# A change to a kernel

A Trainium2 kernel in raw Bass. Each change is traced through the code before it is run; then its result is given, and at the end why.

## The inputs

From the reference program:

~~~python
D_MODEL = 1024
BATCH = 1
SEQ = 512
DEPTH = 1
D_MIX = D_MODEL
D_A = D_MIX // 2
D_B = D_MIX - D_A
HEAD_A = 64
G_A = D_A // HEAD_A
HEAD_B = 64
H_B = D_B // HEAD_B
CHUNK = 128
DECAY_RANK = 64
ICLR_RANK = 64
LN_EPS = 1e-5
GN_EPS = 64e-5
ALPHA = (2 * DEPTH) ** 0.25
BETA = (8 * DEPTH) ** -0.25
N_COLS_A = 3 * D_A
N_COLS_B = 4 * D_B + DECAY_RANK + ICLR_RANK
N_COLS = N_COLS_A + N_COLS_B
DEPTH_2 = 2
N_MIXERS = 2
N_MLA = (DEPTH_2 + 1) // 2
N_HGRN = DEPTH_2 // 2
MLA_HEADS = 8
MLA_Q_LORA = 512
MLA_KV_LORA = 256
MLA_NOPE = 128
MLA_ROPE = 64
MLA_V = 128
ROPE_BASE = 10000.0
ATTN_BLOCK = 128
HGRN_HEADS = 8
HGRN_DK = D_MODEL // HGRN_HEADS
HGRN_DV = D_MODEL // HGRN_HEADS
HGRN_CHUNK = 32
D_FF = 4 * D_MODEL
EPS = 1e-6
_drawn_inputs = setup_inputs
def setup_inputs(seed=0):
    out = dict(first_inputs(seed))
    for name, value in second_inputs(seed + 1).items():
        if name != "x":
            out[name + "_2"] = value
    return out
def setup_inputs(seed=0):
    import zlib
    import numpy as np
    out = dict(_drawn_inputs(seed))
    spreads = {}
    factors = {'ln_v_g': 7.281,
     'ln_v_b': 28.845,
     'gn_g': 4.516,
     'gn_b': 3.895,
     'hgrn_lb_logits_2': 8.0,
     'b_spatial': 3.641}
    for name, (base, spread) in spreads.items():
        noise = np.random.default_rng([zlib.crc32(name.encode()), seed]).standard_normal(out[name].shape)
        drawn = base * np.exp(spread * noise) if base else spread * noise
        out[name] = __import__('jax').numpy.asarray(drawn.astype(out[name].dtype))
    for name, factor in factors.items():
        out[name] = (out[name] * factor).astype(out[name].dtype)
    return out
~~~

## The kernel

This version passes the check below. Parts that the changes do not touch are left out, as marked.

~~~python
from contextlib import ExitStack
import numpy as np
import concourse.bass as bass
from concourse import mybir
F32 = mybir.dt.float32
F32R = mybir.dt.float32r
I32 = mybir.dt.int32
ALU = mybir.AluOpType
ACT = mybir.ActivationFunctionType
AX = mybir.AxisListType.X
P = 128
def block_kernel(nc, x, c, w_ada, b_ada, w_in, mu_b, ln_v_g, ln_v_b, w_spatial, b_spatial, w0, w_up, a0, a_up,
# ... lines 13 to 15 left out
    T, D = x.shape[1], x.shape[2]
    KT = D // P
    TT = T // P
# ... lines 19 to 25 left out
    NQ = FF // D
    HEADS = 8
    NOPE, ROPE = 128, 64
    QL = mla_q_norm.shape[1] // P
    KVL = mla_kv_norm.shape[1] // P
# ... lines 31 to 37 left out
    with ctx:
# ... lines 39 to 41 left out
        def at(name, kb, shape, dt=F32):
            placed[name] = nc.alloc_sbuf_tensor_at(name, shape, dt, offset=base + int(kb * 1024))
            return placed[name]
        def sem(name):
            return ctx.enter_context(nc.semaphore(name))
        WR = at("w_raw", 0, [P, 2, 8, P])
        WH = at("w_high", 8, [P, 2, 8, P], F32R)
        WL = at("w_low", 16, [P, 2, 8, P], F32R)
        XH = at("resid", 24, [P, KT, T])
        AH = at("act_high", 40, [P, KT, T], F32R)
        AL = at("act_low", 56, [P, KT, T], F32R)
        M = at("mix_out", 72, [P, KT, T])
        HH = at("hid_high", 88, [P, KT, T], F32R)
        HL = at("hid_low", 104, [P, KT, T], F32R)
        TMP = [at(f"tmp{n}", 120 + 2 * n, [P, T]) for n in range(6)]
        R1 = at("rstd_a", 132, [P, T])
        R2 = at("rstd_b", 134, [P, T])
# ... lines 59 to 63 left out
        MOD = at("mod", 140.25, [P, 24])
        SMALL = at("small", 140.375, [P, 96])
        CST = at("consts", 140.75, [P, 8])
# ... lines 67 to 103 left out
        S = at("state", 113.25, [P, JA, CH])
# ... lines 105 to 126 left out
        CQ = at("latents", 141, [P, QL + KVL, T])
        CQH = at("latents_high", 153, [P, QL + KVL, T], F32R)
        CQL = at("latents_low", 165, [P, QL + KVL, T], F32R)
        R3 = at("rstd_kv", 187, [P, T])
# ... lines 131 to 136 left out
        PRB = [at(f"probs{n}", (187, 189, 149, 151)[n], [P, T]) for n in range(TT)]
        PT = at("probs_t", 191, [P, 2, TT, P])
        COS = at("cos", 195, [P, T])
# ... lines 140 to 146 stand in the diff
        KG = at("hg_k", 145, [P, T])
        BG = at("hg_b", 147, [P, T])
# ... lines 149 to 174 left out
        LNSQ = at("ln_squares", 88, [P, KT, T])
        BON = at("bonus", 120, [P, JA, T])
        SQP = at("sq_prep", 120, [P, JA, T])
        FC = at("inv_freq_sb", 205, [P, 1])
# ... lines 179 to 184 left out
        PB = [ctx.enter_context(nc.psum_tensor(f"bank{n}", [P, 512], F32)) for n in range(8)]
# ... lines 186 to 219 left out
        V0 = N0 + 5 * HEADS // 2
        F0 = V0 + KT
        G0 = F0 + 2 * KT * NQ
        W0 = G0 + 4 * HEADS
        E0 = W0 + KT
        NJ = E0 + 2 * KT * NQ
        USE = {"in": 0, "out": 1, "mla": 2, "mla_o": 3, 0: 4, 1: 6, "hgrn_o": 8, 2: 9}
        HALF = [slice(0, T // 2), slice(T // 2, T)]
        HALF_T = TT // 2
# ... lines 229 to 234 stand in the diff
            if c == c0 + KT - 1:
                return WHZ, WLZ
            if c == c0 + KT:
                return WHY, WLY
            s = (c + 1) % 2 if c in (c0 + KT + 1, c0 + KT + 2) else c % 2
            return WH[:, s], WL[:, s]
# ... lines 241 to 246 left out
        pos_loaded = sem("pos_loaded")
        ada_loaded = [sem("ada_loaded0"), sem("ada_loaded1")]
        w_loaded = [sem("w_loaded0"), sem("w_loaded1")]
        w_hi, w_lo = sem("w_hi"), sem("w_lo")
        job_done = sem("job_done")
        act_hi, act_lo = sem("act_hi"), sem("act_lo")
# ... lines 253 to 257 left out
        free = {n: sem("free_" + n) for n in ("a", "b", "o", "mi", "h", "mo", "f0", "g", "go", "f1")}
# ... lines 259 to 279 left out
        ln_pe, ln_dve, ln_act = sem("ln_pe"), sem("ln_dve"), sem("ln_act")
        nm_dve, nm_pe, nm_act, nm_sq = sem("nm_dve"), sem("nm_pe"), sem("nm_act"), sem("nm_sq")
        rp_ang, rp_sin = sem("rp_ang"), sem("rp_sin")
# ... lines 283 to 290 left out
        nm_dev, pre_sq, gained = sem("nm_dev"), sem("pre_sq"), sem("gained")
        f_up, f_dn = [sem("free_up0"), sem("free_up1")], [sem("free_dn0"), sem("free_dn1")]
        g_vt, g_vc = sem("g_vt"), sem("g_vc")
        g_sig, g_gate, g_f, g_ln, g_diff, g_exp, g_ops, g_sc, g_at, g_kt, g_inc, g_st, g_out, g_sq, g_ss, g_sd, g_fin = (
            sem("g_" + n) for n in ("sig", "gate", "f", "ln", "diff", "exp", "ops", "sc", "at", "kt", "inc", "st", "out",
# ... lines 296 to 310 left out
        def loads(c):
            return c // 2 + 1 + sum(1 for d in DOUBLE if d <= c and d % 2 == c % 2)
# ... lines 313 to 317 left out
        def add_tile_squares(engine, use, src=M):
# ... lines 319 to 325 left out
        GLN, BLN = MOD[:, 0:KT], MOD[:, KT:2 * KT]
        LAT_BANK = (PB[1], PB[0], PB[4], PB[5], PB[1], PB[0])
        LAT = [QL + k for k in range(KVL)] + list(range(QL))
        RQ, RQS, RQN = (SMALL[:, 32 + TT * n:32 + TT * (n + 1)] for n in range(3))
# ... lines 330 to 354 left out
        def _(sp):
# ... lines 356 to 424 left out
        def _(gp):
# ... lines 426 to 466 left out
                             pattern=[[0, NH], [-1, P]], channel_multiplier=1).then_inc(wsp_masked, 1)
            def low(c0, r=0, kt=8, m=P):
                gp.wait_ge(w_hi, c0 + 1 + r)
# ... lines 470 to 476 stand in the diff
                        .then_inc(act_lo, 1)
            def low_x(c, c0):
                wh, wl = weights(c, c0)
                gp.wait_ge(w_hi, c + 1)
                gp.tensor_tensor(wl[:, :, :], WR[:, c % 2, :, :], wh[:, :, :].bitcast(F32), ALU.subtract)\
                    .then_inc(w_lo, 1)
            def low_half(b, h):
                for k in range(KT):
                    n = (2 * b + h) * KT + k + 1
                    gp.wait_ge(gained, n + KT)
                    gp.wait_ge(act_hi, (USE[b] + h) * KT + k + 1)
                    gp.tensor_tensor(AL[:, k, HALF[h]], M[:, k, HALF[h]], AH[:, k, HALF[h]].bitcast(F32),
                                     ALU.subtract).then_inc(act_lo, 1)
# ... lines 490 to 556 left out
            low(H0 - 1, m=ROPE)
            for g in range(VGRP):
                low(H0 + g)
            low(rope_job(0), kt=QL)
            for n in range(HEADS):
                low(nope_job(n), kt=QL)
                if n and n % 2 == 0:
# ... lines 564 to 576 stand in the diff
            gp.memset(TG[0][:, :], 1.0)
            gp.memset(HRST[:, :], 1.0)
            gp.memset(AT[:, :, :], 0.0)
            low(F0 + 5)
# ... lines 581 to 596 left out
            with gp.Fori(2, HEADS * 2) as i:
                for s in range(2):
                    low(G0 + s, i * 2)
            low_mixer_out(W0)
            boundary(2, W0)
            low_mlp(E0)
            low_x(NJ - 2, NJ - KT)
# ... lines 604 to 628 stand in the diff
                pe.wait_ge(const_ready, 1)
                for signal, n in waits:
                    pe.wait_ge(signal, n)
# ... lines 632 to 655 left out
            def part(c, bank_credit, use, k0, k1, hi=AH, lo=AL):
                if k0 == 0:
                    pe.wait_ge(w_lo, c + 1)
                    pe.wait_ge(*bank_credit)
                for k in range(k0, k1):
                    pe.wait_ge(act_lo, KT * USE[use] + k + 1)
                    for w, a in ((WH, hi), (WH, lo), (WL, hi)):
                        mm = pe.matmul(PB[c % 2][:, :], w[:, c % 2, k, :], a[:, k, :],
                                       start=(k == 0 and w is WH and a is hi), stop=(k == KT - 1 and w is WL))
                if k1 == KT:
                    mm.then_inc(job_done, 1)
# ... lines 667 to 852 left out
            def half_job(c, c0, bank, h, hi, lo, passes, hooks=None, k0=0, k1=KT, first=None, last=None):
                wh, wl = weights(c, c0)
# ... lines 855 to 898 left out
            def head(b, c0, fr, f0, n_act):
                c1 = c0 + KT
                def ready(signal, h):
# ... lines 902 to 921 left out
            def after_head(c0, fr, f0, hook=None):
                c = c0 + KT + 3
                wh, wl = weights(c, c0)
# ... lines 925 to 947 left out
            norms = [0]
# ... lines 949 to 982 left out
            def step(n, o):
# ... lines 984 to 1005 left out
                def nope(k0, k1):
                    c = nope_job(n)
                    if k0 == 0:
                        pe.wait_ge(w_lo, c + 1)
# ... lines 1010 to 1016 left out
                    if k1 == QL:
                        mm.then_inc(job_done, 1)
# ... lines 1019 to 1062 left out
                if n is None:
                    part(V0 + 1, (free["mo"], 2), "mla_o", 2, 4)
                if o is not None:
                    values(3)
            mla_pipeline(step)
            part(V0 + 1, (free["mo"], 2), "mla_o", 4, KT - 1)
            part(V0, (free["mo"], 1), "mla_o", KT - 1, KT)
# ... lines 1070 to 1076 stand in the diff
            tail(0, V0, free["mo"], 0, squares_at(0), AH, AL)
            head(0, V0, free["mo"], 0, squares_at(0))
            def mlp(l, j0, c_before, fr_before, f0_before):
                def up(q, i0):
                    with pe.Fori(i0, KT // 2) as i:
                        for s in range(2):
                            job(j0 + s, q * 2 * KT + i * 2, f_up[l], q * KT + i * 2 + s + 1)
                def down(q, last=False):
                    hold((f_up[l], q * KT + KT + 1))
                    for s in range(2):
                        job(j0 + KT + s, q * 2 * KT, f_dn[l], q * KT + s + 1, hi=HH, lo=HL,
                            ready=(m_hidlo, q * KT + l * NQ * KT) if s == 0 else None)
# ... lines 1089 to 1102 left out
                pe.wait_ge(nm_dve, norms[0])
# ... lines 1104 to 1106 left out
                mm.then_inc(nm_pe, 1)
# ... lines 1108 to 1117 left out
            def hgrn(n, o, second=False):
                if second:
                    pe.wait_ge(w_lo, G0 + 5)
# ... lines 1121 to 1124 left out
                    mm.then_inc(job_done, 1)
# ... lines 1126 to 1188 left out
                mm.then_inc(g_vt, 1)
            hgrn(0, None)
            hgrn(1, 0, second=True)
# ... lines 1192 to 1199 stand in the diff
            mlp(1, E0, W0, free["go"], 0)
            tail(3, NJ - KT, f_dn[1], LAST_DN, squares_at(3), HH, HL)
            def turn_out(h, k0, k1):
                for k in range(k0, k1):
# ... lines 1204 to 1220 left out
        def _(act):
# ... lines 1222 to 1225 left out
            def high(c0, r=0, kt=8, m=P):
                act.wait_ge(w_loaded[c0 % 2], loads(c0) * 16 + r * 8)
                if c0 >= 2:
                    act.wait_ge(job_done, c0 - 1 + r)
                act.activation(WH[:, c0 % 2, 0:kt, 0:m], WR[:, c0 % 2, 0:kt, 0:m], ACT.Copy).then_inc(w_hi, 1)
            for k in range(KT):
                act.wait_ge(x_turned, k + 1)
                act.activation(XH[:, k, :], PB[k % 6][:, :], ACT.Copy).then_inc(x_read, 1)
# ... lines 1234 to 1238 left out
            for k in range(KT):
                act.activation(AH[:, k, :], XH[:, k, :], ACT.Identity, scale=MOD[:, KT + k:KT + k + 1],
                               bias=MOD[:, k:k + 1]).then_inc(act_hi, 1)
            for i in range(3 * JA):
                if i:
                    high(A0 + i + 1)
                act.wait_ge(job_done, A0 + i + 1)
# ... lines 1246 to 1267 left out
            def shifted(n):
                high(B0 + n + 1)
                act.wait_ge(job_done, B0 + n + 1)
# ... lines 1271 to 1305 left out
            def step(k1, s1, k2, s2, k3, s3):
                if k1 is not None:
# ... lines 1308 to 1318 left out
                    act.activation(X1T[:, :, :].rearrange(flat), PB[2][:, 0:JA * CH], ACT.Copy).then_inc(pw_act, 1)
# ... lines 1320 to 1326 left out
                if k1 is not None:
                    act.wait_ge(mv_done, k1 + 1)
                    act.activation(ZS[s1][:, :, :].rearrange(flat), PB[0][:, 0:JA * CH], ACT.Copy).then_inc(mv_read, 1)
                if k1 is not None:
                    act.wait_ge(pw_pe, k1 * 4 + 2)
                    act.activation(X1T[:, :, :].rearrange(flat), PB[2][:, 0:JA * CH], ACT.Copy).then_inc(pw_act, 1)
                if k2 is not None:
                    act.wait_ge(in_pe, k2 * 4 + 3)
                    act.activation(F2[:, :, :].rearrange(flat), PB[5][:, 0:JA * CH], ACT.Copy).then_inc(in_act, 1)
# ... lines 1336 to 1340 left out
                if k1 is not None:
                    act.wait_ge(pw_pe, k1 * 4 + 3)
                    act.activation(X1T[:, :, :].rearrange(flat), PB[2][:, 0:JA * CH], ACT.Copy).then_inc(pw_act, 1)
# ... lines 1344 to 1352 left out
            for k in range(KT):
# ... lines 1354 to 1356 left out
                act.activation(AH[:, k, :], src, ACT.Copy).then_inc(act_hi, 1)
            act.wait_ge(act_lo, 8 * (USE["out"] + 1))
            act.dma_start(PIX[:, :], positions[0].partition_broadcast(P)).then_inc(pos_loaded, 16)
            for h in range(2):
                act.dma_start(FC[h * ROPE:(h + 1) * ROPE, :], inv_freq).then_inc(pos_loaded, 16)
            def square_centred(k):
# ... lines 1363 to 1366 left out
                act.activation(LNSQ[:, k, :], M[:, k, :], ACT.Square).then_inc(ln_sq, 1)
            for k in range(2, 6):
                high(O0 + k)
            for k in range(3):
                square_centred(k)
# ... lines 1372 to 1379 stand in the diff
            high(I0)
# ... lines 1381 to 1386 stand in the diff
            act.activation(PB[5][:, :], R2[:, :], ACT.Exp, scale=-0.5).then_inc(ln_act, 1)
            norms, squares = [0], [0]
            def squares_of(src, n, ready, first):
                for k in range(n):
                    squares[0] += 1
                    if ready is not None:
                        act.wait_ge(ready, first + k)
                    act.wait_ge(nm_sq, squares[0])
                    act.activation(TMP[(squares[0] - 1) % 2][:, :], src[:, k, :], ACT.Square).then_inc(nm_act, 1)
            def rstd_of(n, dst, bank, eps=3):
                norms[0] += 1
                act.wait_ge(nm_pe, norms[0])
                act.activation(dst[:, :], PB[bank][:, :], ACT.Ln, scale=1.0 / n, bias=CST[:, eps:eps + 1])
                act.drain()
                act.activation(dst[:, :], dst[:, :], ACT.Exp, scale=-0.5).then_inc(nm_dev, 1)
            def pre_norm_of_mla():
                for k in range(KT):
# ... lines 1404 to 1418 stand in the diff
            def square_latent(j):
                squares_of(CQ[:, LAT[j]:LAT[j] + 1, :], 1, free["mi"], 3 + j)
            square_latent(0)
            high(I0 + 3)
# ... lines 1423 to 1429 stand in the diff
                act.wait_ge(cq_hi, k + 1)
                latent_high(QL + k)
# ... lines 1432 to 1442 stand in the diff
            def values_copied(g):
                for t in range(TT):
                    if t < TT - 1:
                        act.wait_ge(g_vt, g * (TT - 1) + t + 1)
                    else:
                        act.wait_ge(job_done, H0 + g + 1)
                    act.activation(VALL[:, t, g * 4 * P:(g + 1) * 4 * P], PB[4 + t][:, :], ACT.Copy).then_inc(g_vc, 1)
            values_copied(0)
# ... lines 1451 to 1459 stand in the diff
                    act.wait_ge(h_mx, o * TT + q + 1)
                    act.activation(PRB[q][:, 0:w], PB[SBANK[q]][:, 0:w], ACT.Exp, scale=RQS[:, q:q + 1],
                                   bias=SMALL[:, 8 + q:9 + q], accum_out=SMALL[:, 16 + q:17 + q])
                    act.drain()
                    act.sem_inc(h_exp, 1)
                def turned(q):
                    act.wait_ge(h_pt, o * TT + q + 1)
                    act.activation(PT[:, q % 2, 0:q + 1, :].rearrange("p b s -> p (b s)"),
                                   PB[4 + q % 2][:, 0:(q + 1) * P], ACT.Copy).then_inc(h_ptr, 1)
# ... lines 1469 to 1476 left out
                else:
                    high(key_job(n), kt=KVL)
                if o is not None:
                    exponentials(0)
                    exponentials(1)
                    exponentials(2)
# ... lines 1483 to 1488 stand in the diff
                    act.activation(QN[n % 2][:, :], PB[c % 2][:, :], ACT.Copy).then_inc(h_q, 1)
                if even and n:
                    high(key_job(n), kt=KVL)
# ... lines 1492 to 1495 left out
                if n is not None:
                    if n + 1 < HEADS:
                        high(nope_job(n + 1), kt=QL)
                    else:
                        high(V0)
                    c = key_job(n)
                    act.wait_ge(job_done, c + 1)
# ... lines 1503 to 1508 stand in the diff
                        .then_inc(act_hi, 1)
            mla_pipeline(step)
            def high_x(c, c0, done=None):
                act.wait_ge(w_loaded[c % 2], loads(c) * 16)
                if done is not None:
                    act.wait_ge(job_done, done)
                act.activation(weights(c, c0)[0][:, :, :], WR[:, c % 2, :, :], ACT.Copy).then_inc(w_hi, 1)
            outs = [0]
            def square_out(k, cols, bank=None):
# ... lines 1518 to 1520 left out
                act.wait_ge(nm_sq, squares[0] + (0 if bank is None else 1))
                dst = TMP[(squares[0] - 1) % 2] if bank is None else bank
                act.activation(dst[:, cols], M[:, k, cols], ACT.Square).then_inc(nm_act, 1)
            def boundary(b, c0, gains, scaled=False, prefetched=True):
                whole = slice(0, T)
                last = gains is None
                def dev(h):
# ... lines 1528 to 1531 left out
                    else:
                        for t in range(h * HALF_T, (h + 1) * HALF_T):
                            act.activation(DEVC[:, t:t + 1], PB[2][:, t:t + 1], ACT.Sqrt, scale=PRES[:, t:t + 1],
                                           bias=CST[:, 3:4])
                    act.drain()
                    act.sem_inc(hf_dev, 1)
                def spread(h, k0, k1):
                    if last:
                        return
                    for k in range(k0, k1):
                        act.wait_ge(resid_ready, (2 * b + h + 1) * KT + k + 1)
                        act.activation(M[:, k, HALF[h]], XH[:, k, HALF[h]], ACT.Copy, scale=gain(*gains, k))\
                            .then_inc(gained, 1)
                        act.activation(AH[:, k, HALF[h]], XH[:, k, HALF[h]], ACT.Copy, scale=gain(*gains, k))\
                            .then_inc(act_hi, 1)
# ... lines 1547 to 1553 stand in the diff
                        high_x(c0 + KT - 2, c0)
                    square_out(k, whole)
                high_x(c0 + KT - 1, c0)
                square_out(WHOLE, HALF[0], PB[5])
# ... lines 1558 to 1578 left out
                for k in range(KT):
                    act.wait_ge(act_lo, (USE[b] + 1) * KT + k + 1)
                    act.activation(M[:, k, :], XH[:, k, :], ACT.Square).then_inc(pre_sq, 1)
            boundary(0, V0, (0, 2))
            def mlp(l, j0):
# ... lines 1584 to 1598 left out
                def hidden(q, i, s, bank=None):
                    act.wait_ge(job_done, j0 + 1 + s + q * 2 * KT + i * 2)
# ... lines 1601 to 1615 left out
                if l == 0:
                    act.wait_ge(lb_diff, 1)
                    act.activation(LBS[:, HEADS:3 * HEADS], LBS[:, HEADS:3 * HEADS], ACT.Exp).then_inc(lb_exp, 1)
                with act.Fori(1, NQ - 1) as q:
                    up(q)
                    down(q)
                up(NQ - 1)
                boundary(1 + 2 * l, j0 + 2 * KT * NQ - KT, (1, 0) if l == 0 else None, scaled=True, prefetched=False)
            mlp(0, F0)
            high(G0 + 4)
            rstd_of(D, R1, 2)
            def hgrn(n, o, second=False):
                if o is None:
                    high(G0 + 5)
                else:
                    act.wait_ge(g_sc, o + 1)
                    act.activation(KDT[:, :, :].rearrange("p t d -> p (t d)"), PB[3][:, :], ACT.Copy)\
                        .then_inc(g_kt, 1)
                if n is not None:
# ... lines 1635 to 1639 left out
                    act.activation(TG[2][:, :], FG[:, :], ACT.Ln).then_inc(g_ln, 1)
# ... lines 1641 to 1644 left out
                if o is not None:
                    act.wait_ge(g_out, o + 1)
                    if not second:
                        act.wait_ge(act_lo, 8 * USE["hgrn_o"] + o)
# ... lines 1649 to 1652 left out
                if n is not None:
                    act.wait_ge(g_diff, n + 1)
                    act.activation(QREL[:, :], LREL[:, :], ACT.Exp)
                    act.activation(KREL[:, :], LREL[:, :], ACT.Exp, scale=-1.0)
                    act.activation(KDEC[:, :], TG[0][:, :], ACT.Exp)
                    act.activation(QDEC[:, :], BG[:, :], ACT.Exp)
                    act.activation(EBL[:, :], BG[:, :].rearrange("p (c t) -> p c t", t=HC)[:, :, HC - 1], ACT.Exp)
                    act.drain()
# ... lines 1661 to 1666 stand in the diff
                    act.drain()
# ... lines 1668 to 1673 stand in the diff
                        .then_inc(g_vc, 1)
                    if o is not None:
                        high(G0 + 5, n * 4)
                if o is not None:
                    act.wait_ge(g_fin, o + 1)
                    act.activation(HH[:, bass.ds(o, 1), :], OG[:, :].rearrange("p (a t) -> p a t", a=1), ACT.Copy)\
                        .then_inc(act_hi, 1)
            hgrn(0, None)
            hgrn(1, 0, second=True)
# ... lines 1683 to 1688 stand in the diff
                for a in range(2):
                    act.wait_ge(out_t, 2 * h + a + 1)
                    for t in range(HALF_T if h == 0 else 1):
                        act.activation(OTOK[:, HALF_T * h + t, a * T:(a + 1) * T], OUTB[2 * a + t][:, :], ACT.Copy)\
                            .then_inc(out_h if a == 0 else out_r, 1)
        @block.vector
        def _(dve):
# ... lines 1696 to 1699 left out
            def tt(out_, a, b, op):
                return dve.tensor_tensor(out_, a, b, op)
            def stt(out_, a, sc, b, op0, op1):
                return dve.scalar_tensor_tensor(out=out_, in0=a, scalar=sc, in1=b, op0=op0, op1=op1)
            def after(signal, n=1):
                dve.drain()
                dve.sem_inc(signal, n)
            MUL, ADD, SUB = ALU.mult, ALU.add, ALU.subtract
# ... lines 1708 to 1734 left out
            for k in range(KT):
# ... lines 1736 to 1738 left out
                dve.wait_ge(act_hi, k + 1)
                tt(AL[:, k, :], t[:, :], AH[:, k, :].bitcast(F32), SUB).then_inc(act_lo, 1)
# ... lines 1741 to 1928 left out
            dve.wait_ge(job_done, O0)
# ... lines 1930 to 1943 left out
            def low_out(k):
                src = U[:, k, :] if k < JA else CS[:, k - JA, :]
                dve.wait_ge(act_hi, 8 * USE["out"] + k + 1)
                tt(AL[:, k, :], src, AH[:, k, :].bitcast(F32), SUB).then_inc(act_lo, 1)
# ... lines 1948 to 1965 left out
            def out_tile(k):
                dve.wait_ge(job_done, O0 + k + 1)
# ... lines 1968 to 1985 left out
            dve.wait_ge(ln_pe, 1)
# ... lines 1987 to 1989 left out
            out_tile(3)
            for k in range(3):
# ... lines 1992 to 2015 stand in the diff
                add_square(k)
            out_tile(5)
# ... lines 2018 to 2026 left out
            out_tile(7)
            dve.sem_inc(free["mi"], 2)
# ... lines 2029 to 2050 stand in the diff
            def rstd_ready():
                devs[0] += 1
                dve.wait_ge(nm_dev, devs[0])
            outs = [0]
            def boundary(b, c0, fr, layer, which, adding=False):
                whole = slice(0, T)
                inner = HALF_T * P
                def evict(k, cols, bank):
# ... lines 2059 to 2064 left out
                    dve.sem_inc(fr, 1)
                    dve.sem_inc(mx_out, 1)
                def add_square(cols, first=False, bank=None):
# ... lines 2068 to 2070 left out
                    if first:
                        dve.tensor_copy(SQA[:, cols], t[:, cols]).then_inc(nm_sq, 1)
                    else:
                        tt(SQA[:, cols], t[:, cols], SQA[:, cols], ADD).then_inc(nm_sq, 1)
                    dve.drain()
                def rstd(h):
# ... lines 2077 to 2079 left out
                    dve.sem_inc(nm_sq, 1)
# ... lines 2081 to 2089 left out
                def residual(h, k0, k1):
                    for k in range(k0, k1 + 1):
                        if k < k1:
                            tt(PB[4][:, HALF[k % 2]], M[:, k, HALF[h]], PB[3][:, HALF[h]], MUL)
                        if k > k0:
                            stt(XH[:, k - 1, HALF[h]], PB[4][:, HALF[(k - 1) % 2]], gain(layer, which, k - 1),
                                XH[:, k - 1, HALF[h]], MUL, ADD)
                        dve.drain()
                        if k > k0:
                            dve.sem_inc(resid_ready, 1)
                for k in range(WHOLE):
                    dve.wait_ge(job_done, c0 + k + 1)
# ... lines 2102 to 2104 left out
                for k in range(WHOLE, KT):
                    dve.wait_ge(half_done, SPLIT * b + k - WHOLE + 1)
# ... lines 2107 to 2115 left out
                dve.wait_ge(job_done, c0 + WHOLE + 1)
# ... lines 2117 to 2119 left out
                dve.wait_ge(job_done, c0 + KT - 1)
# ... lines 2121 to 2123 left out
                dve.wait_ge(job_done, c0 + KT)
# ... lines 2125 to 2127 left out
            def rope(dst, src, a, b):
                hf, rows = ROPE // 2, src.shape[0]
                for r in range(0, rows, ROPE):
                    tt(b[r:r + hf, :], src[r + hf:r + ROPE, :], SIN[r + hf:r + ROPE, :], MUL)
                    tt(b[r + hf:r + ROPE, :], src[r:r + hf, :], SIN[r:r + hf, :], MUL)
                tt(a[0:rows, :], src, COS[0:rows, :], MUL)
                dve.drain()
# ... lines 2135 to 2147 stand in the diff
                if j in (KVL - 1, QL + KVL - 1):
# ... lines 2149 to 2155 stand in the diff
                k = LAT[j]
                dve.wait_ge(cqh_ready, j + 1)
                stt(CQL[:, k, :], CQ[:, k, :], col("q_norm", k) if k < QL else col("kv_norm", k - QL),
                    CQH[:, k, :].bitcast(F32), MUL, SUB).then_inc(cq_lo, 1)
            latent(0)
            latent(1)
# ... lines 2162 to 2178 stand in the diff
            for k in range(QL, QL + KVL):
                tt(CQ[:, k, :], CQ[:, k, :], R3[:, :], MUL)
                after(cq_hi)
# ... lines 2182 to 2208 stand in the diff
            dve.tensor_scalar(RQN, RQ, -SCALE, None, MUL)
            dve.sem_inc(h_or, 1)
            dve.wait_ge(const_pool, 2)
            def step(n, o):
                def row_max(q):
# ... lines 2214 to 2220 left out
                    tt(SMALL[:, 8 + q:9 + q], SMALL[:, q:q + 1], RQN[:, q:q + 1], MUL).then_inc(h_mx, 1)
# ... lines 2222 to 2237 left out
                if n is not None and n % 2 == 0:
                    c = rope_job(n)
                    dve.wait_ge(job_done, c + 1)
                    rope(QR[n // 2 % 2][:, :], rope_bank(n)[:, :], TMP[4], TMP[5])
                    after(h_r)
                if o is not None:
                    dve.wait_ge(act_hi, o + 8 * USE["mla_o"] + 1)
                    tt(AL[:, o:o + 1, :], PB[6][:, :].rearrange("p (a t) -> p a t", a=1),
                       AH[:, o:o + 1, :].bitcast(F32), SUB)
# ... lines 2247 to 2252 stand in the diff
            l0, l1 = col("lb", 0, n), col("lb", n, n)
            tt(LBS[:, 0:n], l0, l1, ALU.max)
            dve.drain()
            tt(LBS[:, n:2 * n], l0, LBS[:, 0:n], SUB)
            tt(LBS[:, 2 * n:3 * n], l1, LBS[:, 0:n], SUB)
            after(lb_diff)
# ... lines 2259 to 2274 left out
            def mlp(l, j0):
# ... lines 2276 to 2278 left out
                def up(q):
                    with dve.Fori(0, KT // 2) as i:
                        for s in range(2):
# ... lines 2282 to 2286 left out
                            tt(HL[:, bass.ds(i * 2 + s, 1), :], TMP[4 + s][:, :].rearrange("p (a t) -> p a t", a=1),
                               HH[:, bass.ds(i * 2 + s, 1), :].bitcast(F32), SUB).then_inc(m_hidlo, 1)
                def down(q, first):
                    with dve.Fori(0, KT // 2) as i:
                        for s in range(2):
                            dve.wait_ge(job_done, q * 2 * KT + i * 2 + j0 + KT + s + 1)
# ... lines 2293 to 2302 left out
                dve.wait_ge(nm_pe, 4 + 2 * l)
# ... lines 2304 to 2322 left out
            def hgrn(n, o, second=False):
                def scaled(j, dst):
                    dve.wait_ge(job_done, n * 4 + G0 + j + 1)
                    bank = head_bank(G0, j) if o is None else PB[4] if second and j == 0 else PB[(G0 + j) % 2]
# ... lines 2327 to 2387 left out
            dve.sem_inc(free["go"], 2)
# ... lines 2389 to 2419 left out
~~~

## The check

Each version is built for the chip and then run in the instruction-level simulator with its race detector on. The run must end, and the outputs must be finite and agree with the reference within bounds. A version can fail by a data race, a semaphore race, a deadlock, NaN or inf, wrong values, a read of memory that it has not written, or a refusal by the build. The simulator fills memory that was never written with NaN and refuses most reads of bytes that still belong to an earlier tile. The race detector takes semaphore waits and drains, with what follows from them, as order. Queue order serves between TensorE's matmuls and transposes, except in the row-tile case below; on another engine it does not order a compute instruction's write after an earlier compute instruction's read, whatever the distance. It also counts as data races, when nothing orders them, two engines on one PSUM bank and 32-partition quadrant, reads included; two matmuls from different row tiles of one tiling mode into one bank and quadrant; and two Pool instructions in which different Q7 cores both read or both write the same 16 partitions, the cores being counted from each operand's start partition. A wait on an engine's compute instruction covers its earlier compute instructions. Most reads of SBUF or PSUM bytes last written under another tensor's name are refused, padding included.

## Change 1, to the kernel above

~~~diff
--- before.py
+++ after.py
@@ -140,7 +140,7 @@
         SIN = at("sin", 197, [P, T])
         ANG = at("angle", 199, [P, T])
         ANGK = at("angle_k", 201, [P, T], I32)
-        PIX = at("positions_sb", 141, [P, T], I32)
+        PIX = at("positions_sb", 195, [P, T], I32)
         CMASK = at("causal_mask", 203, [P, P])
         QG = at("hg_q", 141, [P, T])
         FG = at("hg_f", 143, [P, T])
@@ -229,6 +229,9 @@
         SPLIT = 3
         WHOLE = KT - SPLIT
         OUTB = [PB[6], PB[7], PB[0], PB[1]]
+        SPARE = {c0 + 2 + n: (at(f"w_high_s{c0}_{n}", kb + 8 * n, [P, 8, P], F32R),
+                              at(f"w_low_s{c0}_{n}", kb + 8 * n + 4, [P, 8, P], F32R))
+                 for c0, kb in ((V0, 88), (W0, 40)) for n in range(2)}
         def weights(c, c0):
             if c == c0 + KT - 2 or c == c0 + KT + 3:
                 return WHX, WLX
@@ -470,7 +473,8 @@
                 gp.tensor_tensor(WL[:, c0 % 2, 0:kt, 0:m], WR[:, c0 % 2, 0:kt, 0:m],
                                  WH[:, c0 % 2, 0:kt, 0:m].bitcast(F32), ALU.subtract).then_inc(w_lo, 1)
             def low_of_gained(norm, use):
-                for k in range(KT):
+                gp.wait_ge(act_lo, KT * USE[use] + 1)
+                for k in range(1, KT):
                     gp.wait_ge(gained, KT * norm + k + 1)
                     gp.wait_ge(act_hi, KT * USE[use] + k + 1)
                     gp.tensor_tensor(AL[:, k, :], LNSQ[:, k, :], AH[:, k, :].bitcast(F32), ALU.subtract)\
@@ -564,13 +568,21 @@
                     low(rope_job(n), kt=QL)
                 low(key_job(n), kt=KVL)
             def low_mixer_out(c0):
-                with gp.Fori(0, KT // 2 - 1) as i:
-                    for s in range(2):
-                        low(c0 + s, i * 2)
+                low(c0)
+                low(c0 + 1)
+                low_spare(c0 + 2)
+                low_spare(c0 + 3)
+                low(c0 + 4)
+                low(c0 + 5)
             def low_mlp(c0, i0=2):
                 with gp.Fori(i0, NQ * KT - 1) as i:
                     for s in range(2):
                         low(c0 + s, i * 2)
+            def low_spare(c):
+                wh, wl = SPARE[c]
+                gp.wait_ge(w_hi, c + 1)
+                gp.tensor_tensor(wl[:, :, :], WR[:, c % 2, :, :], wh[:, :, :].bitcast(F32), ALU.subtract)\
+                    .then_inc(w_lo, 1)
             low_mixer_out(V0)
             boundary(0, V0)
             low(F0 + 4)
@@ -604,25 +616,19 @@
             low_x(NJ - 1, NJ - KT)
         @block.tensor
         def _(pe):
-            def job(c0, r, fr, n, kt=8, m=P, hi=AH, lo=AL, k0=0, token_major=False, ready=None, bank=None):
+            def job(c0, r, fr, n, kt=8, m=P, hi=AH, lo=AL, k0=0, ready=None, bank=None,
+                    spare=None):
                 s = c0 % 2
                 bank = bank or PB[s]
+                wh, wl = spare or (WH[:, s], WL[:, s])
                 pe.wait_ge(w_lo, c0 + 1 + r)
                 pe.wait_ge(fr, n)
-                if not token_major:
-                    for k in range(kt):
-                        if ready is not None:
-                            pe.wait_ge(ready[0], ready[1] + k + 1)
-                        for w, a in ((WH, hi), (WH, lo), (WL, hi)):
-                            mm = pe.matmul(bank[0:m, :], w[:, s, k, 0:m], a[:, k0 + k, :],
-                                           start=(k == 0 and w is WH and a is hi), stop=(k == kt - 1 and w is WL))
-                else:
-                    for t in range(TT):
-                        for k in range(kt):
-                            for w, a in ((WH, hi), (WH, lo), (WL, hi)):
-                                mm = pe.matmul(PB[s][:, t * P:(t + 1) * P], a[:, k0 + k, t * P:(t + 1) * P],
-                                               w[:, s, k, :], start=(k == 0 and w is WH and a is hi),
-                                               stop=(k == kt - 1 and w is WL))
+                for k in range(kt):
+                    if ready is not None:
+                        pe.wait_ge(ready[0], ready[1] + k + 1)
+                    for n_, (w, a) in enumerate(((wh, hi), (wh, lo), (wl, hi))):
+                        mm = pe.matmul(bank[0:m, :], w[:, k, 0:m], a[:, k0 + k, :],
+                                       start=(k == 0 and n_ == 0), stop=(k == kt - 1 and n_ == 2))
                 mm.then_inc(job_done, 1)
             def hold(*waits):
                 waits = [(signal, pe.to_reg(n)) for signal, n in waits]
@@ -1070,7 +1076,7 @@
             part(V0 + 1, (free["mo"], 2), "mla_o", KT - 1, KT)
             def whole_jobs(c0, fr, f0, hi, lo):
                 for k in range(2, WHOLE):
-                    job(c0 + k, 0, fr, f0 + k + 1, hi=hi, lo=lo)
+                    job(c0 + k, 0, fr, f0 + k + 1, hi=hi, lo=lo, spare=SPARE.get(c0 + k))
             def squares_at(n):
                 return QL + KVL + 11 * n + WHOLE + SPLIT
             whole_jobs(V0, free["mo"], 0, AH, AL)
@@ -1192,8 +1198,9 @@
             with pe.Fori(2, HEADS) as h:
                 hgrn(h, h - 1)
             hgrn(None, HEADS - 1)
+            part(W0 + 1, (free["go"], 2), "hgrn_o", 4, KT - 1, HH, HL)
             part(W0, (free["go"], 1), "hgrn_o", KT - 1, KT, HH, HL)
-            part(W0 + 1, (free["go"], 2), "hgrn_o", 4, KT, HH, HL)
+            part(W0 + 1, (free["go"], 2), "hgrn_o", KT - 1, KT, HH, HL)
             whole_jobs(W0, free["go"], 0, HH, HL)
             tail(2, W0, free["go"], 0, squares_at(2), HH, HL)
             head(2, W0, free["go"], 0, squares_at(2))
@@ -1372,8 +1379,6 @@
             high(O0 + 6)
             square_centred(3)
             high(O0 + 7)
-            act.wait_ge(rp_ang, 1)
-            act.activation(SIN[:, :], ANG[:, :], ACT.Sin).then_inc(rp_sin, 1)
             square_centred(4)
             act.activation(SMALL[:, 44:44 + TT], CST[:, 3:4].broadcast_to([P, TT]), ACT.Ln)
             square_centred(5)
@@ -1381,6 +1386,8 @@
             square_centred(6)
             high(I0 + 1)
             square_centred(KT - 1)
+            act.wait_ge(ln_pe, 2)
+            act.activation(R1[:, :], PB[3][:, :], ACT.Square, scale=1.0 / D).then_inc(ln_act, 1)
             act.wait_ge(ln_dve, 3)
             act.activation(R2[:, :], R2[:, :], ACT.Ln, bias=CST[:, 0:1])
             act.drain()
@@ -1404,15 +1411,16 @@
                     act.wait_ge(resid_ready, k + 1)
                     act.activation(AH[:, k, :], M[:, k, :], ACT.Identity, scale=GLN[:, k:k + 1],
                                    bias=BLN[:, k:k + 1]).then_inc(act_hi, 1)
-                    act.activation(LNSQ[:, k, :], M[:, k, :], ACT.Identity, scale=GLN[:, k:k + 1],
-                                   bias=BLN[:, k:k + 1]).then_inc(gained, 1)
+                    if k:
+                        act.activation(LNSQ[:, k, :], M[:, k, :], ACT.Identity, scale=GLN[:, k:k + 1],
+                                       bias=BLN[:, k:k + 1]).then_inc(gained, 1)
                 for k in range(KT):
                     act.wait_ge(act_lo, KT * USE["mla"] + k + 1)
                     act.activation(LNSQ[:, k, :], M[:, k, :], ACT.Square, scale=col("ln_g", k), bias=col("ln_b", k))\
                         .then_inc(pre_sq, 1)
             pre_norm_of_mla()
             high(I0 + 2)
-            rstd_of(D, R1, 2)
+            norms[0] += 1
             def latent_high(k):
                 g = col("q_norm", k) if k < QL else col("kv_norm", k - QL)
                 act.activation(CQH[:, k, :], CQ[:, k, :], ACT.Copy, scale=g).then_inc(cqh_ready, 1)
@@ -1423,7 +1431,13 @@
             square_latent(1)
             high(I0 + 4)
             square_latent(2)
-            rstd_of(KVL * P, R3, 3)
+            norms[0] += 1
+            act.wait_ge(nm_pe, norms[0])
+            act.activation(R3[:, :], PB[3][:, :], ACT.Ln, scale=1.0 / (KVL * P))
+            act.activation(R1[:, :], PB[2][:, :], ACT.Ln, scale=1.0 / D, bias=CST[:, 3:4])
+            act.drain()
+            act.activation(R3[:, :], R3[:, :], ACT.Exp, scale=-0.5).then_inc(nm_dev, 1)
+            act.activation(R1[:, :], R1[:, :], ACT.Exp, scale=-0.5).then_inc(nm_dev, 1)
             high(I0 + 5)
             square_latent(3)
             for k in range(KVL):
@@ -1432,11 +1446,12 @@
             latent_high(0)
             latent_high(1)
             high(I0 + 6)
-            act.wait_ge(rp_ang, 2)
-            act.activation(COS[:, :], ANG[:, :], ACT.Sin).then_inc(rp_sin, 1)
             square_latent(4)
             latent_high(2)
             high(H0)
+            act.wait_ge(rp_ang, 1)
+            act.activation(SIN[:, :], ANG[:, :], ACT.Sin).then_inc(rp_sin, 1)
+            act.activation(COS[:, :], COS[:, :], ACT.Sin).then_inc(rp_sin, 1)
             square_latent(5)
             latent_high(3)
             high(H0 + 1)
@@ -1451,9 +1466,12 @@
             high(N0, kt=QL)
             norms[0] += 1
             act.wait_ge(nm_pe, norms[0])
-            act.activation(RQ, PB[2][:, 0:TT], ACT.Sqrt, scale=1.0 / (QL * P), bias=CST[:, 3:4]).then_inc(nm_dev, 1)
+            act.activation(RQ, PB[2][:, 0:TT], ACT.Sqrt, scale=1.0 / (QL * P)).then_inc(nm_dev, 1)
             act.sem_inc(h_q, 1)
             values_copied(1)
+            def high_spare(c):
+                act.wait_ge(w_loaded[c % 2], loads(c) * 16)
+                act.activation(SPARE[c][0][:, :, :], WR[:, c % 2, :, :], ACT.Copy).then_inc(w_hi, 1)
             def step(n, o):
                 def exponentials(q):
                     w = (q + 1) * P
@@ -1483,6 +1501,8 @@
                     turned(0)
                     turned(1)
                     exponentials(3)
+                if n is None:
+                    high_spare(V0 + 2)
                 if n is not None:
                     c = nope_job(n)
                     act.wait_ge(job_done, c + 1)
@@ -1503,6 +1523,8 @@
                     act.activation(KN[n % 2][:, :], PB[c % 2][:, :], ACT.Copy).then_inc(h_q, 1)
                 if o is not None and n is not None and not even:
                     turned(3)
+                if n is None:
+                    high_spare(V0 + 3)
                 if o is not None:
                     act.wait_ge(h_o, o + 1)
                     act.activation(AH[:, o:o + 1, :], PB[6][:, :].rearrange("p (a t) -> p a t", a=1), ACT.Copy)\
@@ -1547,7 +1569,10 @@
                 for k in range(WHOLE):
                     if k == 0 and not prefetched:
                         high(c0 + 1)
-                    if 0 < k < WHOLE - 1:
+                    if c0 + 2 in SPARE:
+                        if k == WHOLE - 3:
+                            high(c0 + WHOLE - 1)
+                    elif 0 < k < WHOLE - 1:
                         high(c0 + 1 + k)
                     if k == WHOLE - 2:
                         high(c0 + WHOLE)
@@ -1661,6 +1686,8 @@
                     act.sem_inc(g_exp, 1)
                 if n is not None and o is not None:
                     high(G0 + 4, n * 4)
+                if n is None:
+                    act.activation(SMALL[:, 44:45], CST[:, 3:4], ACT.Ln)
                 if o is not None:
                     act.wait_ge(g_ss, o + 1)
                     act.activation(OSD[:, :], PB[7][:, :], ACT.Ln, scale=1.0 / P, bias=CST[:, 3:4])
@@ -1668,6 +1695,9 @@
                     act.activation(OSD[:, :], OSD[:, :], ACT.Exp, scale=-0.5).then_inc(g_sd, 1)
                     act.wait_ge(free["g"], o * 4 + 6)
                     act.activation(GG[:, :], TG[3][:, :], ACT.Silu).then_inc(g_gate, 1)
+                if n is None:
+                    act.wait_ge(job_done, W0)
+                    high_spare(W0 + 2)
                 if n is not None:
                     act.wait_ge(g_vt, n + 1 + VGRP * (TT - 1))
                     act.activation(VG[:, :, :].rearrange("p t d -> p (t d)"), PB[7][:, :], ACT.Copy)\
@@ -1683,6 +1713,7 @@
             with act.Fori(2, HEADS) as h:
                 hgrn(h, h - 1)
             hgrn(None, HEADS - 1)
+            high_spare(W0 + 3)
             boundary(2, W0, (1, 2))
             mlp(1, E0)
             for h in range(2):
@@ -1992,24 +2023,6 @@
                 centred(M[:, k, :]).then_inc(ln_sub, 1)
             for k in range(5, KT):
                 centred(XH[:, k, :])
-            dve.wait_ge(pos_loaded, 48)
-            dve.tensor_copy(ANG[:, :], PIX[:, :])
-            dve.drain()
-            dve.tensor_scalar(ANG[:, :], ANG[:, :], FC[:, 0:1], None, MUL)
-            dve.drain()
-            dve.tensor_scalar(ANGK[:, :], ANG[:, :], float(1 / (2 * np.pi)), None, MUL)
-            dve.drain()
-            dve.tensor_copy(SIN[:, :], ANGK[:, :])
-            dve.drain()
-            hi1 = 6.28125
-            hi2 = float(np.float32(2 * np.pi - hi1))
-            hi2 = float(np.frombuffer((np.frombuffer(np.float32(hi2).tobytes(), np.uint32) & np.uint32(0xFFFFF000))
-                                      .tobytes(), np.float32)[0])
-            for part in (hi1, hi2, float(2 * np.pi - hi1 - hi2)):
-                stt(ANG[:, :], SIN[:, :], -part, ANG[:, :], MUL, ADD)
-                dve.drain()
-            dve.tensor_scalar(ANG[:, :], ANG[:, :], -3.1415925, 3.1415925, ALU.max, ALU.min)
-            after(rp_ang)
             out_tile(4)
             for k in (1, 2):
                 add_centred(k)
@@ -2029,22 +2042,26 @@
             dve.wait_ge(ln_pe, 2)
             def less_mean(k):
                 stt(M[:, k, :], PB[3][:, :], -1.0 / D, M[:, k, :], MUL, ADD)
-            dve.tensor_scalar(R1[:, :], PB[3][:, :], 1.0 / D, None, MUL)
-            dve.drain()
-            stt(R1[:, :], PB[3][:, :], 1.0 / D, R1[:, :], MUL, MUL)
-            dve.drain()
+            dve.wait_ge(ln_act, 1)
             dve.wait_ge(ln_pe, 3)
             stt(R2[:, :], PB[4][:, :], 1.0 / D, R1[:, :], MUL, SUB)
             after(ln_dve)
             for k in range(4):
                 less_mean(k)
             dve.drain()
-            dve.wait_ge(ln_act, 1)
+            dve.wait_ge(ln_act, 2)
             for k in range(KT):
                 tt(M[:, k, :], M[:, k, :], PB[5][:, :], MUL).then_inc(resid_ready, 1)
-                if k + 4 < KT:
-                    less_mean(k + 4)
-                dve.drain()
+                if 0 < k < KT - 3:
+                    less_mean(k + 3)
+                if k == 1:
+                    dve.wait_ge(act_hi, KT * USE["mla"] + 1)
+                    tt(AL[:, 0, :], LNSQ[:, 0, :], AH[:, 0, :].bitcast(F32), SUB).then_inc(act_lo, 1)
+                dve.drain()
+                if k == 0:
+                    dve.tensor_scalar(LNSQ[:, 0, :], M[:, 0, :], GLN[:, 0:1], BLN[:, 0:1], MUL, ADD)\
+                        .then_inc(gained, 1)
+                    dve.drain()
             def residual(k):
                 dve.tensor_scalar(XH[:, k, :], M[:, k, :], col("ln_g", k), col("ln_b", k), MUL, ADD)
             squares, devs = [0], [0]
@@ -2135,13 +2152,16 @@
                 return tt(dst, a[0:rows, :], b[0:rows, :], ADD)
             dve.sem_inc(nm_sq, 2)
             add_tile_squares(dve, 0, LNSQ)
-            rstd_ready()
+            EPS = 1e-6
+            dve.wait_ge(nm_pe, 1)
+            dve.tensor_scalar(R2[:, :], PB[2][:, :], EPS / D, EPS * EPS, MUL, ADD)
+            dve.drain()
             def latent_square(j):
                 squares[0] += 1
                 dve.wait_ge(nm_act, squares[0])
                 t, total = TMP[(squares[0] - 1) % 2], (SQK if j < KVL else SQA)
                 if j in (0, KVL):
-                    dve.tensor_copy(total[:, :], t[:, :]).then_inc(nm_sq, 1)
+                    stt(total[:, :], R2[:, :], float(QL if j else KVL), t[:, :], MUL, ADD).then_inc(nm_sq, 1)
                 else:
                     tt(total[:, :], total[:, :], t[:, :], ADD).then_inc(nm_sq, 1)
                 dve.drain()
@@ -2149,7 +2169,7 @@
                     dve.sem_inc(nm_dve, 1)
             def latent(j):
                 dve.wait_ge(job_done, I0 + j + 1)
-                tt(CQ[:, LAT[j], :], LAT_BANK[j][:, :], R1[:, :], MUL)
+                dve.tensor_copy(CQ[:, LAT[j], :], LAT_BANK[j][:, :])
                 dve.drain()
                 dve.sem_inc(free["mi"], 1)
             def latent_low(j):
@@ -2162,17 +2182,6 @@
             latent_square(0)
             latent_square(1)
             latent(2)
-            for k in range(0, 3):
-                residual(k)
-            dve.wait_ge(rp_sin, 1)
-            dve.tensor_scalar(ANG[:, :], ANG[:, :], float(np.pi / 2), None, ADD)
-            dve.drain()
-            dve.tensor_scalar(COS[:, :], ANG[:, :], float(np.pi), float(-2 * np.pi), ALU.is_gt, MUL)
-            dve.drain()
-            tt(ANG[:, :], ANG[:, :], COS[:, :], ADD)
-            dve.drain()
-            dve.tensor_scalar(ANG[:, :], ANG[:, :], -3.1415925, 3.1415925, ALU.max, ALU.min)
-            after(rp_ang)
             latent_square(2)
             latent(3)
             rstd_ready()
@@ -2182,27 +2191,50 @@
             latent_square(3)
             for j in range(4):
                 latent_low(j)
-            for k in range(3, 5):
-                residual(k)
+            dve.wait_ge(pos_loaded, 48)
+            dve.tensor_copy(ANG[:, :], PIX[:, :])
+            dve.drain()
+            dve.tensor_scalar(ANG[:, :], ANG[:, :], FC[:, 0:1], None, MUL)
+            dve.drain()
+            dve.tensor_scalar(ANGK[:, :], ANG[:, :], float(1 / (2 * np.pi)), None, MUL)
+            dve.drain()
+            dve.tensor_copy(SIN[:, :], ANGK[:, :])
+            dve.drain()
             latent(4)
             latent_square(4)
             latent_low(4)
-            for k in range(5, KT):
-                residual(k)
+            hi1 = 6.28125
+            hi2 = float(np.float32(2 * np.pi - hi1))
+            hi2 = float(np.frombuffer((np.frombuffer(np.float32(hi2).tobytes(), np.uint32) & np.uint32(0xFFFFF000))
+                                      .tobytes(), np.float32)[0])
+            for part in (hi1, hi2, float(2 * np.pi - hi1 - hi2)):
+                stt(ANG[:, :], SIN[:, :], -part, ANG[:, :], MUL, ADD)
+                dve.drain()
+            dve.tensor_scalar(ANG[:, :], ANG[:, :], -3.1415925, 3.1415925, ALU.max, ALU.min)
+            dve.drain()
+            dve.tensor_scalar(COS[:, :], ANG[:, :], float(np.pi / 2), None, ADD)
+            dve.drain()
+            dve.tensor_scalar(TMP[3][:, :], COS[:, :], float(np.pi), float(-2 * np.pi), ALU.is_gt, MUL)
+            dve.drain()
+            tt(COS[:, :], COS[:, :], TMP[3][:, :], ADD)
+            dve.drain()
+            dve.tensor_scalar(COS[:, :], COS[:, :], -3.1415925, 3.1415925, ALU.max, ALU.min)
+            after(rp_ang)
             latent(5)
-            for r in (ROPE // 2, ROPE + ROPE // 2):
-                dve.tensor_scalar(SIN[r:r + ROPE // 2, :], SIN[r:r + ROPE // 2, :], -1.0, None, MUL)
             latent_square(5)
             latent_low(5)
             dve.wait_ge(rp_sin, 2)
+            for r in (ROPE // 2, ROPE + ROPE // 2):
+                dve.tensor_scalar(SIN[r:r + ROPE // 2, :], SIN[r:r + ROPE // 2, :], -1.0, None, MUL)
+            dve.drain()
+            rstd_ready()
             dve.wait_ge(job_done, H0)
             tt(TMP[2][0:ROPE, :], PB[(H0 - 1) % 2][0:ROPE, :], R1[0:ROPE, :], MUL)
             dve.drain()
             rope(KR[0:ROPE, :], TMP[2][0:ROPE, :], TMP[4], TMP[5])
             tt(KR[ROPE:P, :], TMP[4][0:ROPE, :], TMP[5][0:ROPE, :], ADD)
             after(kr_ready)
-            devs[0] += 1
-            dve.wait_ge(nm_dev, devs[0])
+            rstd_ready()
             dve.reciprocal(RQ, RQ)
             dve.drain()
             dve.tensor_scalar(RQS, RQ, SCALE, None, MUL)
@@ -2247,6 +2279,9 @@
                     dve.drain()
                     dve.sem_inc(act_lo, 1)
                     dve.sem_inc(h_or, 1)
+                if n is not None and n % 2:
+                    residual(n - 1)
+                    residual(n)
             dve.sem_inc(free["mo"], 2)
             mla_pipeline(step)
             n = HEADS
~~~

### Trace

1. Hunks in diff order.
- `PIX` moves from 141 to 195, the start of `COS`.
- `SPARE`: four 4 KiB tiles per mixer-out, at 88..104 for V0 and 40..56 for W0.
- Pool `low_of_gained` starts at k=1; `low_mixer_out` is unrolled with `low_spare`.
- PE `job` loses `token_major` and gains `spare`; the W0/W0+1 parts are reordered.
- ACT: Sin moves later; a Square of PB[3] goes into R1 with an extra `ln_act`; `gained` skips k=0; R1 and R3 are computed together; `high_spare` calls and a dummy Ln are added.
- DVE: the angle block moves; LNSQ[0] and AL[0] are made there; R2 holds an epsilon term; latents stay raw; `residual` moves into the MLA steps.

2. `PIX` at 195. `COS` covers 195..197. The DMA is issued after `act_lo` reaches 16. DVE waits `pos_loaded` 48, copies PIX to ANG and drains; only later does it write `COS`. The old address 141 would now meet CQ (141..153), since latents 0..3 come first, so the move fits. Earlier tenants of 195 are in left-out lines.

3. SPARE addresses, with WHOLE = 5. V0+2 takes 88 and 92, V0+3 takes 96 and 100: exactly HH's 16 KiB, also LNSQ. W0+2 takes 40 and 44, W0+3 takes 48 and 52: exactly AH.
- For W0, is AH still being read? ACT waits `job_done` W0 before `high_spare(W0 + 2)`, so all projections that read AH are finished; the mixer-out jobs read HH and HL. Pool's `wl` writes follow `w_hi`, which carries that order. AH is rewritten by `spread`, after `resid_ready` for boundary 2; the residual needs the norm over all eight output tiles, so jobs W0+2 and W0+3 have ended. Each k of each half is rewritten before that part of AH is read by name.
- For V0, LNSQ's last printed readers precede DVE's `latent(0)`, and HH is next written in the MLP. Whether a hidden MLA tile, such as VALL, lies in 88..104 is not printed.

4. Weight order and slots. ACT in `hgrn(7, 6)` calls `high(G0 + 4, 28)` = W0 and `high(G0 + 5, 28)` = W0+1; then come W0+2 and W0+3, then in the boundary k=2 gives `high(c0 + 4)` and k=3 gives `high(c0 + 5)`. Pool unrolls c0..c0+5 in the same order. `high(c0 + 4)` waits `job_done` c0+3, so slot 0's last user c0 is past; `high(c0 + 5)` waits c0+4, past c0+1. For V0 the former boundary began at c0+2, so V0 and V0+1 were already prefetched; the spare calls follow. MLP boundaries have c0 = F0+56 or E0+56, neither plus 2 in SPARE, so the old branch remains. The WR load for c0+2 needs Pool's `low(c0)`, which depends on nothing later on ACT; SP's own waits are hidden.

5. Part order: W0+1 does k 4..6, then W0 ends with k=7, then W0+1 ends. `job_done` still rises W0 first. The banks PB[0] and PB[1] are distinct, and `start` occurs only at k=0.

6. R1 via ACT. ACT waits `ln_pe` 2, reads PB[3], increments `ln_act` to 1. DVE touches PB[3] again only after `ln_act` 1; its `less_mean` follows. The value (sum/D)² equals the removed product. ACT then needs `ln_dve` 3, raised after DVE read R1. Exp makes `ln_act` 2, and DVE's second wait became 2. No deadlock: DVE's work before `ln_act` 1 does not need ACT past the Square. The bank-collision rule of the Trainium skill's PSUM page is met here.

7. Loop over k. Tiles 0..3 are centred beforehand. k=0 multiplies, drains, writes LNSQ[0]. k=1 multiplies M[1], centres tile 4, waits `act_hi` 17, writes AL[0], making `act_lo` 17. k=4 centres 7 after an earlier centring of 4 at k=1; k=7 multiplies a centred tile. ACT makes AH[0] from `resid_ready` 1 alone, so the wait ends.
- Can two engines' `gained` increments be confused? DVE's increment is drained before M[1]'s `resid_ready` 2, on which ACT's first increment depends. Pool's k=1 wait for 2 therefore has one meaning. The total stays 8, matching `low_half`'s `n + KT`.
- `act_lo`: Pool waits 17 before adding 18..24. ACT squares LNSQ[0] only after 17, so DVE's read has passed.

8. Epsilon algebra. `R2 = PB[2]*EPS/D + EPS²` is eps/R1². Latents stay raw; the first total adds R2*KVL (j=0) or R2*QL (j=2). Summing 128 partitions and scaling by 1/(KVL·128) or 1/(QL·128) yields raw mean square plus eps/R1², so raw times the reciprocal root equals the former double normalisation. Dropping the bias in Ln and Sqrt is consistent. R2's earlier ACT read is covered by `ln_act` 2.

9. PB[2] lifetime. DVE reads after `nm_pe` 1; ACT reads after `nm_pe` 2, which needs DVE's second `nm_dve`. The third norm rewrites PB[2] after `nm_dve` 3, raised by `latent_square(5)`, which waits for ACT's sixth square, queued after the drained R1 Ln. Ordered.

10. `nm_dev`: ACT raises R3, R1, RQ as 1, 2, 3. DVE waits 1 before using R3, 2 before R1 with the key rope, 3 before RQ. Both Ln operations are drained before the Exps.

11. Rope angles. DVE drains ANG, shifts into COS, wraps through TMP[3], raises `rp_ang` 1 after `latent_square(4)`, which ACT has already fed. ACT then takes both sines, and DVE waits `rp_sin` 2 before sign flips. `latent_square(5)` waits an ACT square that sits behind the sines, which need only `rp_ang`: no cycle. `high(H0)` needs jobs through I0+5, whose bank PB[0] was freed by `latent(1)`. TMP[3] is printed with no other user in this span; SQA and SQK's places are hidden.

12. `residual` for odd n writes pairs 0..7 of XH by n=7. M is next rewritten by the V0 eviction on the same DVE, after many drains; XH is next read at boundary 0. The dummy Ln writes SMALL 44, already a dummy column beyond RQN's 40..44. Removed `token_major` has no printed caller.

13. Weighing. No fault is met in the printed lines. The riskiest new access is the spare weight over AH and HH; for AH, `act.wait_ge(job_done, W0)` closes it, while HH's region depends partly on hidden tile addresses. The split `gained` count is closed by `resid_ready`. The forecast is a pass, with a residual chance of a data race over a hidden tenant.

Verdict before the run: it passes the check (chance of passing: 77 in 100).

### Result

The version passed the check. It also gave the right result on a Trainium2 chip.

## Why change 1 passed

A near version failed with a data race:

~~~text
RaceCondition: Single-core race (core 0)
WRITE(latents_144) without proper synchronization with prior op WRITE(positions_sb_166) that updates pos_loaded to 16, but this WRITE only waited on pos_loaded >= 0. The prior op is SDMA packets on HWDGE queue of Activation (qActDynamicHW) engines 0,1,2,3,4,5,6,7,8,9,10,11,12,13,14,15 (#1 on engine 0).
Prior Instruction I-8780 : ACT DMACopy wait:S[act_lo]>=16 out=[dt.int32@positions_sb_166_set:[[512, 128], [1, 512]]] in=[dt.int32@in_positions_2_set:[[0, 128], [1, 512]]] queue=qActDynamicHW mode=Copy oob_is_err=True cce_op=AluOpType.bypass single_packet=False ant_dge_precooked=True  update:S[pos_loaded]+=16
[cut]
~~~

From that version to this one:

~~~diff
--- before.py
+++ after.py
@@ -141,5 +141,5 @@
         ANG = at("angle", 199, [P, T])
         ANGK = at("angle_k", 201, [P, T], I32)
-        PIX = at("positions_sb", 141, [P, T], I32)
+        PIX = at("positions_sb", 195, [P, T], I32)
         CMASK = at("causal_mask", 203, [P, P])
         QG = at("hg_q", 141, [P, T])
@@ -1649,5 +1649,5 @@
             mlp(0, F0)
             high(G0 + 4)
-            norms[0] += 1
+            rstd_of(D, R1, 2)
             def hgrn(n, o, second=False):
                 if o is None:
@@ -2063,7 +2063,4 @@
                         .then_inc(gained, 1)
                     dve.drain()
-                if k == KT - 4:
-                    less_mean(KT - 1)
-                    dve.drain()
             def residual(k):
                 dve.tensor_scalar(XH[:, k, :], M[:, k, :], col("ln_g", k), col("ln_b", k), MUL, ADD)
~~~

The change moves DVE's angle block, and `dve.wait_ge(pos_loaded, 48)` with it, from before `out_tile(4)` to after the `latent_low` loop. In the old kernel that early wait protected the overlap of `PIX` with `CQ`, both at 141: DVE had waited for the positions before it wrote any latent.

With the wait late, `latent(0)` to `latent(3)` write `CQ` first. Each tile takes 2 KiB. `LAT[0]` is 4, at 149, and `LAT[2]` is 0, at 141. So `latent(2)` is the likely writer in the near version's message, which names `WRITE(latents_144)` against `WRITE(positions_sb_166)` with a wait of only `pos_loaded >= 0`. The part of the message shown does not name the latent tile.

`PIX = at("positions_sb", 195, [P, T], I32)` removes that overlap. The bytes at 195 are those of `COS`, which in this block DVE writes only after `dve.wait_ge(pos_loaded, 48)`, the copy of `PIX` into `ANG` and a drain. The count 48 is three DMAs of 16: one for `PIX`, two for `FC`.

The deciding rule comes from the message: a write over a DMA's destination must be ordered after that DMA's completion, by a wait on its semaphore or by what follows from waits and drains. The DMA page agrees that only the full increment means that the data has landed.

The trace in hindsight. The forecast was right. Step 2 decided it: it saw that "The old address 141 would now meet CQ" and that `COS` is written only after the wait and drain. The near version's message confirms the first half. Step 13 ranked the spare weights as riskiest; no run shows them failing. Open doubts rested on left-out lines: earlier tenants of 195 (step 2), hidden MLA tiles in 88..104 (step 3), SP's waits (step 4) and the places of SQA and SQK (step 11). The pass shows no fault there under the check; the chip run gave the right result.

To carry over. When a DMA wait moves later on an engine, list the writes that now come before it and compare their byte ranges, tile by tile, with the DMA's destination, since the old wait may also have guarded an address overlap.
